# A change to a kernel

A Trainium2 kernel in raw Bass. Each change is traced through the code before it is run; then its result is given, and at the end why.

## The inputs

From the reference program:

~~~python
D_MODEL = 2048
BATCH = 1
SEQ = 512
DEPTH = 1
DEC_BATCH = 8
DEC_SEQ = 8
PAST_LEN = 4096
PAGE_SIZE = 128
MIX_WIDTH = D_MODEL
GLA_WIDTH = 3 * MIX_WIDTH // 8
ML_WIDTH = 3 * MIX_WIDTH // 8
S5_WIDTH = MIX_WIDTH - GLA_WIDTH - ML_WIDTH
GLA_HEADS = 6
GLA_DV = GLA_WIDTH // GLA_HEADS
GLA_DK = GLA_DV // 2
GLA_RANK = 16
GLA_TAU = 16.0
GLA_CHUNK = 16
ML_HEADS = 6
ML_DH = ML_WIDTH // ML_HEADS
ML_CHUNK = 64
S5_CH = 16
S5_GROUPS = S5_WIDTH // S5_CH
S5_P = 64
PEER_HEADS = 8
PEER_DQ = 256
N_KEYS = 128
N_EXPERTS = N_KEYS * N_KEYS
PEER_TOPK = 16
PEER_BLOCK = 64
NORM_EPS = 1e-6
IN_SPLITS = (GLA_HEADS * GLA_DK, GLA_HEADS * GLA_DK, GLA_WIDTH, GLA_WIDTH, GLA_RANK,
             ML_WIDTH, ML_WIDTH, ML_WIDTH, ML_WIDTH, ML_HEADS, ML_HEADS, S5_WIDTH)
IN_COLS = 2 * GLA_HEADS * GLA_DK + 2 * GLA_WIDTH + GLA_RANK + 4 * ML_WIDTH + 2 * ML_HEADS + S5_WIDTH
kernel_name = 'hymba_gla_mlstm_s5_peer_adaln_step'
~~~

The reference program's inputs, by name, type and shape:

~~~text
x_prompt: float32 [1, 512, 2048]
x_sample: float32 [8, 8, 2048]
state_gla: float32 [1, 8, 6, 64, 128]
state_mlstm_c: float32 [1, 8, 6, 128, 128]
state_mlstm_n: float32 [1, 8, 6, 128]
state_mlstm_m: float32 [1, 8, 6]
state_s5_re: float32 [1, 8, 32, 64]
state_s5_im: float32 [1, 8, 32, 64]
c_prompt: float32 [1, 2048]
c_sample: float32 [8, 2048]
w_ada: float32 [1, 2048, 12288]
b_ada: float32 [1, 12288]
norm_gain: float32 [1, 2, 2048]
w_in: float32 [1, 2048, 5916]
gla_w_gate_up: float32 [1, 16, 384]
gla_b_gate: float32 [1, 384]
gla_norm_gain: float32 [1, 768]
ml_b_igate: float32 [1, 6]
ml_b_fgate: float32 [1, 6]
ml_norm_gain: float32 [1, 768]
s5_lambda_re: float32 [1, 32, 64]
s5_lambda_im: float32 [1, 32, 64]
s5_log_dt: float32 [1, 32]
s5_b_re: float32 [1, 32, 64, 16]
s5_b_im: float32 [1, 32, 64, 16]
s5_c_re: float32 [1, 32, 16, 64]
s5_c_im: float32 [1, 32, 16, 64]
s5_d: float32 [1, 32, 16]
s5_w_glu: float32 [1, 512, 512]
s5_b_glu: float32 [1, 512]
s5_norm_gain: float32 [1, 512]
w_out: float32 [1, 2048, 2048]
peer_w_q: float32 [1, 2048, 2048]
peer_sub_keys: float32 [1, 8, 2, 128, 128]
peer_u: float32 [1, 16384, 2048]
peer_v: float32 [1, 16384, 2048]
final_gain: float32 [2048]
~~~

## The kernel

This version passes the check below. Parts that the changes do not touch are left out, as marked.

~~~python
from contextlib import ExitStack
import numpy as np
import concourse.bass as bass
from concourse import mybir
ALU = mybir.AluOpType
ACT = mybir.ActivationFunctionType
AX = mybir.AxisListType
F32 = mybir.dt.float32
F32R = mybir.dt.float32r
U32 = mybir.dt.uint32
I32 = mybir.dt.int32
P = 128
D = 2048
KC = D // P
NSEQ, SLEN = 8, 8
TP, TS = 512, NSEQ * SLEN
T = TP + TS
HALF = T // 2
NT = 5
# ... lines 20 to 26 left out
PH, NK, TOPK = 8, 128, 16
TBLK = 32
TD = 384
RND = 8
# ... lines 31 to 33 left out
WT = 256
NCOND = 1 + NSEQ
Z_GG, Z_MO, Z_SU, Z_GQ, Z_GK, Z_MQ, Z_MK, Z_N = 0, 6, 12, 16, 19, 22, 28, 34
V_NG1, V_NG2, V_FG, V_BADA, V_GG, V_MG, V_SG, V_BGLU, V_SD, V_BG, V_LRE, V_LIM, V_LDT, V_N = (
# ... lines 38 to 42 left out
class Chain:
    def __init__(self, eng, sem):
        self.eng, self.sem, self.n, self.loop = eng, sem, 0, None
# ... lines 46 to 51 left out
    def enter(self, i, per):
        self.loop, self.start, self.per = i * per, self.n, per
    def leave(self, count):
        assert self.n - self.start == self.per, (self.n - self.start, self.per)
        self.n, self.loop = self.start + self.per * count, None
def build(nc, a, o):
    ctx = ExitStack()
    with ctx:
        def sb(name, cols, dt=F32, rows=P):
            return ctx.enter_context(nc.sbuf_tensor(name, [rows, cols], dt))
        def sem(name):
            return ctx.enter_context(nc.semaphore(name))
        ident, ones, iota = sb("ident", P), sb("ones", P), sb("iota", P)
        vec = sb("vec", V_N)
        modT = sb("modT", 96 * NCOND)
        siluc = sb("siluc", KC * NCOND)
        scaleg = sb("scaleg", KC * NCOND)
# ... lines 69 to 76 left out
        rstd = sb("rstd", T)
        gate_tmp = sb("gate_tmp", TS)[:, :]
        attw = sb("attw", 4 * P + 2 * TS)
        ada_rows = sb("ada_rows", 2 * WT)
        silu32, fold9 = sb("silu32", KC * 32), sb("fold9", 16)
        AR = 46720
        arena_at = nc.sbuf_base
        arena = sb("arena", AR)
        def rounded(name, off, n):
            assert off + n <= AR
            return nc.alloc_sbuf_tensor_at(name, [P, n], F32R, offset=arena_at + 4 * off)
        def at(off, n, rows=P):
            assert off + n <= AR
            return arena[0:rows, off:off + n]
        HT, RING, ZF = 0, KC * T, KC * T + 2 * KC * WT
        MV = ZF + Z_N * T
        SM = MV + NT * 768
        GV = SM + 3 * T
        MO = ZF + Z_MO * T
# ... lines 96 to 101 stand in the diff
        sq = at(GV, 2 * T).rearrange("p (b t) -> p b t", t=T)
        gvT, mvT = (at(x, NT * 768).rearrange("p (n c) -> p n c", c=768) for x in (GV, MV))
        wsmall = at(GV + 2 * T, KC * 70).rearrange("p (c n) -> p c n", n=70)
        rows = at(SM, 3 * T).rearrange("p (r t) -> p r t", t=T)
        mixT = zF[:, 0:KC, :]
# ... lines 107 to 116 left out
        g_wgu = rstd[0:16, 0:384]
# ... lines 118 to 135 left out
        m_h = [zF[:, Z_MQ + h, :] for h in range(HEADS)]
        assert r2 + 516 + 2064 + 384 + 2048 <= RING
        def raw_head(c):
            return zF[:, Z_MQ + c - 6] if c >= 6 else zF[:, (Z_GK if c % 2 else Z_GQ) + c // 2]
        n_sq = at(0, 2 * T).rearrange("p (b t) -> p b t", t=T)
        n_rs = at(2 * T, 2 * T).rearrange("p (b t) -> p b t", t=T)
# ... lines 142 to 149 left out
        assert LATE + 10752 <= SM
# ... lines 151 to 156 left out
        s_rhos = at(MO + 2880, 72)
        s_rhosm = at(MO + 2952, 72)
        s_gl = zF[:, Z_SU:Z_SU + 4, :]
# ... lines 160 to 166 stand in the diff
        U0 = 2 * KC * T
        blk_raw = [at(U0 + 2 * D * s, D) for s in range(3)]
        blk_lo = [rounded(f"blk_lo{s}", U0 + 2 * D * s, D) for s in range(3)]
        blk_hi = [rounded(f"blk_hi{s}", U0 + 2 * D * s + D, D) for s in range(3)]
# ... lines 171 to 174 left out
        p_sc = at(C0, NT * 2 * PH * NK).rearrange("p (n c k) -> p n c k", n=NT, k=NK)
        R1 = C0 + NT * 2 * PH * NK
        p_keys = at(R1, 2 * PH * NK).rearrange("p (c n) -> p c n", n=NK)
# ... lines 178 to 196 left out
        stage = [at(C0 + s * NK * TBLK, NK * TBLK).rearrange("p (i t) -> p i t", t=TBLK) for s in range(2)]
# ... lines 198 to 213 left out
        xfin = at(10240, KC * T).rearrange("p (c t) -> p c t", t=T)
        sqf = at(26624, 2 * T).rearrange("p (b t) -> p b t", t=T)
        smp = at(28160, 4 * TS).rearrange("p (c b t) -> p c b t", c=4, t=SLEN)
        PS = ctx.enter_context(nc.psum_tensor("PS", [P, 4096], F32))
        def bank(n, lo=0, cols=512, rows_=P, base=0):
            return PS[base:base + rows_, 512 * n + lo:512 * n + lo + cols]
        def tail(pair):
            return bank(5, 192, TS) if pair == 1 else bank(1, TS * pair, TS)
        def flat(pair, cols=T):
            return PS[:, 1024 * pair:1024 * pair + cols]
        def split(pair):
            return PS[:, 1024 * pair:1024 * pair + 1024].rearrange("p (b t) -> p b t", b=2)[:, :, 0:HALF]
        def halves(ap):
            return ap.rearrange("p (b t) -> p b t", b=2)
        def seqs(ap):
            return ap.rearrange("p (b t) -> p b t", t=SLEN)
        gd = nc.dram_tensor("gate_scratch", (P, TD // TBLK, NK, TBLK), F32, kind="Internal").ap()
        ad = nc.dram_tensor("activation_scratch", (P, NK, T), F32, kind="Internal").ap()
        xd = nc.dram_tensor("x_scratch", (P, KC, T), F32, kind="Internal").ap()
        act_table = ad.rearrange("p i (t o) -> (p i t) o", o=1)
        v_table = a["peer_v"].rearrange("i p d -> (i p) d")
        cond_in, x_in, small_in = sem("cond_in"), sem("x_in"), sem("small_in")
        ring_in = [sem(f"ring{s}_in") for s in range(2)]
# ... lines 237 to 241 left out
        mod1_made = sem("mod1_made")
        ada_made, ada_out, ada_turned = sem("ada_made"), sem("ada_out"), sem("ada_turned")
        prod_made, prod_out = sem("prod_made"), sem("prod_out")
# ... lines 245 to 251 stand in the diff
                                                               sem("gla_sm"), sem("gla_att"), sem("gla_attw"))
        gla_oout, gla_kvs, gla_states = sem("gla_oout"), sem("gla_kvs"), sem("gla_states")
        ml_state_in = [sem(f"ml_state{k}_in") for k in range(2)]
# ... lines 255 to 262 left out
        hn_gate, hn_sq, hn_sum, hn_ms, hn_root, hn_out = (sem("hn_gate"), sem("hn_sq"), sem("hn_sum"), sem("hn_ms"),
                                                          sem("hn_root"), sem("hn_out"))
# ... lines 265 to 267 left out
        s5_exp, s5_dt, s5_sum = sem("s5_exp"), sem("s5_dt"), sem("s5_sum")
        gla_oatt, s5_ldt = sem("gla_oatt"), sem("s5_ldt")
        s5_bu, s5_buout, s5_h, s5_y, s5_yout = (sem("s5_bu"), sem("s5_buout"), sem("s5_h"), sem("s5_y"),
# ... lines 271 to 278 stand in the diff
        oh_made, g_made, g_out = sem("oh_made"), sem("g_made"), sem("g_out")
        g_saved = [sem(f"stage{k}_saved") for k in range(2)]
        blk_in = [sem(f"blk{k}_in") for k in range(3)]
# ... lines 282 to 286 left out
        ev_hi_made, ev_lo_made, co_made, co_hi_made, co_lo_made = (sem("ev_hi_made"), sem("ev_lo_made"), sem("co_made"),
                                                                   sem("co_hi_made"), sem("co_lo_made"))
        ev_made, vp_made, acc_made = sem("ev_made"), sem("vp_made"), sem("acc_made")
# ... lines 290 to 296 stand in the diff
        A_END = [16 * (1 + len([n for n in range(NQ, NB_ALL) if n % 3 == k])) for k in range(3)]
        def co_step(n):
            if n < RND:
# ... lines 300 to 305 left out
        TILES = ([("f", n) for n in F_TILES[0:5]] + [("v", n) for n in V_TILES[0:3]] + [("f", n) for n in F_TILES[5:14]]
# ... lines 307 to 311 left out
        Y_Z, Y_ADA, Y_OUT, Y_END = 16, 16 + len(TILES), 48 + len(TILES), 56 + len(TILES)
        def ring_fills(y):
            return 16 * (y // 2 + 1)
# ... lines 315 to 323 left out
        def _(sp):
            def spent(y):
# ... lines 326 to 329 left out
                if y < Y_OUT:
                    return ada_made, 16 + y - Y_ADA + 1
                return prod_made, 2 * (y - Y_OUT) + 2
            def load(y):
# ... lines 334 to 340 left out
                elif y < Y_OUT:
                    w = a["w_ada"][16 + y - Y_ADA]
                else:
                    w = a["w_out"][y - Y_OUT]
                sp.dma_start(ring[y % 2], w.rearrange("p (c n) -> p c n", c=KC)).then_inc(ring_in[y % 2], 16)
            sp.dma_start(siluc[:, :], a["cT"]).then_inc(cond_in, 16)
            sp.dma_start(vec[:, :], a["vecs"]).then_inc(small_in, 16)
            sp.dma_start(gbias[:, :], a["gate_bias"]).then_inc(small_in, 16)
            sp.dma_start(m0[:, :], a["m0"]).then_inc(small_in, 16)
            sp.dma_start(xT, a["xT"]).then_inc(x_in, 16)
# ... lines 351 to 353 left out
            for lo, n, dst in ((0, 16, 0), (16, 6, 32), (22, 6, 64)):
                sp.dma_start(wsmall[:, :, dst:dst + n],
# ... lines 356 to 359 left out
            for k in range(2):
                for g in range(2):
                    sp.dma_start(s_B[64 * g:64 * g + 64, k, :, 16 * g:16 * g + 16], a["s5_b"][k, g]).then_inc(s5_in, 16)
# ... lines 363 to 369 stand in the diff
                if h >= 2:
                    sp.wait_ge(ml_stored[h % 2], 64 * (h // 2))
                cs = m_Cs[:, h % 2]
                sp.dma_start(cs[:, :, 0:P], a["state_c"][:, h].rearrange("b k v -> k b v")).then_inc(ml_state_in[h % 2], 16)
                sp.dma_start(cs[:, :, P], a["state_n"][h], allow_slow_non_contiguous=True).then_inc(ml_state_in[h % 2], 16)
            def store_ml(h):
                sp.wait_ge(ml_head, h + 1)
                cs = m_Cs[:, h % 2]
                sp.dma_start(o["c_p"][h], m_C[:, 3, 0:P]).then_inc(ml_stored[h % 2], 16)
                sp.dma_start(o["n_p"][:, h:h + 1], m_C[:, 3, P:P + 1], allow_slow_non_contiguous=True).then_inc(ml_stored[h % 2], 16)
                sp.dma_start(o["c_s"][:, h].rearrange("b k v -> k b v"), cs[:, :, 0:P]).then_inc(ml_stored[h % 2], 16)
                sp.dma_start(o["n_s"][h], cs[:, :, P], allow_slow_non_contiguous=True).then_inc(ml_stored[h % 2], 16)
# ... lines 382 to 394 left out
            load(Y_OUT)
            load(Y_OUT + 1)
            for k in range(2):
                sp.wait_ge(ml_stored[k], 64 * HEADS // 2)
            sp.wait_ge(m_stored, 32)
# ... lines 400 to 413 stand in the diff
                load_block(a["w_q"][n], n, n)
            for n in range(3, NQ + 2):
                sp.wait_ge(blk_made, n - 2)
                load_block(a["w_q"][n] if n < NQ else a["peer_ut"][n - NQ], n, n % 3)
            with sp.Fori(0, (NB_ALL - NQ - 2) // 3) as i:
# ... lines 419 to 443 left out
            for k in range(3, UNITS):
                load_value(k)
                for q in range(2, NK // 4):
# ... lines 447 to 453 stand in the diff
            sp.wait_ge(y_out, 64)
        @block.gpsimd
        def _(pool):
# ... lines 457 to 459 left out
            pool.affine_select(out=ident[:, :], in_=ident[:, :], compare_op=ALU.not_equal, fill=1.0, base=0,
# ... lines 461 to 463 left out
            step(pool.tensor_tensor(fold9[:, 0:NCOND], ident[:, 0:NCOND], ident[:, 32:32 + NCOND], ALU.add))
            step(pool.tensor_tensor(fold9[:, 0:NCOND], fold9[:, 0:NCOND], ident[:, 64:64 + NCOND], ALU.add))
            step(pool.tensor_tensor(fold9[:, 0:NCOND], fold9[:, 0:NCOND], ident[:, 96:96 + NCOND], ALU.add))
            pool.iota(iota[:, :], [[1, P]], base=0, channel_multiplier=0,
# ... lines 468 to 474 left out
            def keep(ap, pattern, mult, fill=0.0, base=0):
                step(pool.affine_select(out=ap, in_=ap, compare_op=ALU.is_ge, fill=fill, base=base,
# ... lines 477 to 481 left out
            keep(seqs(scap[:, :]), [[-SLEN, NSEQ], [0, SLEN]], 1, -BIG)
# ... lines 483 to 507 left out
            for p in range(3):
                if p:
                    pool.wait_ge(gla_stored, 32 * p)
                pool.dma_start(g_S0, a["state_gla"].rearrange("b (p q) v -> p q b v", q=P)[p]).then_inc(gla_state_in, 16)
                pool.wait_ge(gla_states, p + 1)
                pool.dma_start(o["gla_p"].rearrange("(p q) v -> p q v", q=P)[p], g_S[:, 0, :]).then_inc(gla_stored, 16)
                pool.dma_start(o["gla_s"].rearrange("b (p q) v -> p q b v", q=P)[p], g_S0).then_inc(gla_stored, 16)
            pool.wait_ge(gla_stored, 96)
            pool.wait_ge(s5_stored, 32)
            for h in range(HEADS):
                cs = m_Cs[:, h % 2]
# ... lines 519 to 522 left out
                pool.tensor_copy(m_nbs, cs[:, :, P:P + 1].broadcast_to([P, NSEQ, P])).then_inc(ml_spread, 1)
                pool.wait_ge(ml_kw, h + 1)
                pool.tensor_tensor(m_kwm, m_kw[0:TS, 4:5, :].broadcast_to([TS, NSEQ, P]),
                                   segm[:, :].unsqueeze(2).broadcast_to([TS, NSEQ, P]), ALU.mult).then_inc(ml_spread, 1)
            pool.wait_ge(norm_made, 2)
            step(pool.iota(tcol[:, 0:1], [[0, 1]], base=TD, channel_multiplier=1, allow_small_or_imprecise_dtypes=True))
            for h in range(2):
                step(pool.iota(tcol[TS * h:TS * h + TS, 1:2], [[0, 1]], base=TP, channel_multiplier=1,
                               allow_small_or_imprecise_dtypes=True))
            pool.sem_inc(cols_made, 1)
            def act_column(k, s):
                dst, idx = ((act3, aidx3), (act4, aidx4))[k]
                pool.indirect_dma_start(out=dst[:, s:s + 1], out_offset=None, in_=act_table,
                                        in_offset=bass.IndirectOffsetOnAxis(ap=idx[:, s:s + 1], axis=0)
                                        ).then_inc(act_in[k], 16)
            def value_rows(s):
# ... lines 539 to 541 left out
                pool.indirect_dma_start(out=v_rows[s % ROWS], out_offset=None, in_=v_table,
                                        in_offset=bass.IndirectOffsetOnAxis(ap=idx, axis=0)
# ... lines 544 to 556 left out
        def _(act):
            step = Chain(act, act_step)
            def square_chunks(src, dst, n0):
                for c in range(KC):
# ... lines 561 to 566 stand in the diff
                        act.wait_ge(ada_made, i * 2 + (s + 1))
                        act.wait_ge(ada_turned, i * 2 + (s + 1))
                        act.activation(ada_rows[:, WT * s:WT * s + WT], bank(2 * s + 1, 0, WT),
                                       ACT.Copy).then_inc(ada_out, 1)
            def ada_tile_out(u):
                act.wait_ge(ada_made, 16 + u + 1)
                act.wait_ge(ada_turned, 16 + u + 1)
                act.activation(ada_rows[:, WT * (u % 2):WT * (u % 2) + WT], bank(3, 0, WT),
                               ACT.Copy).then_inc(ada_out, 1)
            def root(n0):
                act.wait_ge(ms_made, n0 + 1)
                act.activation(rstd[:, :], rstd[:, :], ACT.Sqrt).then_inc(root_made, 1)
# ... lines 579 to 582 left out
            act.activation(silu32[:, :].rearrange("p (c n) -> p c n", n=32)[:, :, 0:NCOND],
                           siluc[:, :].rearrange("p (c n) -> p c n", n=NCOND), ACT.Silu).then_inc(silu_made, 1)
            act.wait_ge(x_in, 16)
            square_chunks(xT, sq, 0)
# ... lines 587 to 589 left out
            act.wait_ge(small_in, 48)
            act.activation(s_par[:, 0], vec[:, V_LDT:V_LDT + 16], ACT.Exp).then_inc(s5_ldt, 1)
# ... lines 592 to 597 left out
            act.activation(rows[0:16, 0], PS[0:16, 3072:3072 + T], ACT.Copy).then_inc(small_out, 1)
            act.activation(rows[0:HEADS, 1], PS[32:32 + HEADS, 3072:3072 + T], ACT.Identity,
# ... lines 600 to 602 left out
            def s5_turned():
                for k in range(2):
                    act.wait_ge(s5_bt, k + 1)
                    act.activation(s_BT[:, k].rearrange("p q c -> p (q c)"), bank(2 + k), ACT.Copy).then_inc(s5_ready, 1)
# ... lines 607 to 621 left out
            def gla_keys():
                for n in range(NT):
                    nr = P if n < 4 else TS
                    act.wait_ge(gla_tr, n + 1)
                    act.activation(g_kd[0:nr, n, :], bank(2 + n, 0, 384, nr), ACT.Copy).then_inc(gla_ktok, 1)
            def gla_values(p):
                act.wait_ge(gla_oatt, NT * (p + 1))
                for hh, zc in ((0, Z_GQ), (1, Z_GK)):
                    step(act.activation(zF[:, zc + p, 0:TP], bank(4 + hh), ACT.Copy))
                    act.activation(zF[:, zc + p, TP:T], bank(2 + hh, 256, TS), ACT.Copy).then_inc(gla_oout, 1)
            def ml_logs():
                act.wait_ge(gla_stored, 96)
# ... lines 634 to 645 left out
            def job_out(job, u):
# ... lines 647 to 649 left out
                if kind == "f":
                    act.activation(zF[:, 2 * n + j // 2, HALF * (j % 2):HALF * (j % 2) + HALF], bank(job % 2, 0, HALF),
                                   ACT.Copy).then_inc(z_out, 1)
                else:
                    nr = P if j < 4 else TS
                    lo = WT * (n % 3)
                    act.activation((gvT if n < 3 else mvT)[0:nr, j, lo:lo + WT], bank(job % 2, 0, WT, nr),
                                   ACT.Copy).then_inc(z_out, 1)
            for u in range(len(TILES)):
                for job in range(FIRST[u], FIRST[u + 1]):
                    if job == FIRST[11]:
                        act.wait_ge(s5_yout, 20)
                    if job == FIRST[17] - 2:
                        act.wait_ge(gla_stored, 96)
# ... lines 664 to 680 left out
            for h in range(HEADS):
                act.wait_ge(ml_bc, h + 1)
                act.activation(m_E[:, 0:TP], bank(2), ACT.Copy)
                act.activation(m_E[:, TP:T], tail(1), ACT.Copy).then_inc(ml_floor, 1)
# ... lines 685 to 690 left out
            act.activation(zF[:, Z_GG:Z_GG + 6], zF[:, Z_GG:Z_GG + 6], ACT.Silu).then_inc(hn_gate, 1)
            act.activation(zF[:, Z_MO:Z_MO + 6], zF[:, Z_MO:Z_MO + 6], ACT.Sigmoid).then_inc(hn_gate, 1)
# ... lines 693 to 696 left out
            for c in range(12 + 1):
# ... lines 698 to 701 left out
                if c >= 1:
                    act.wait_ge(hn_ms, c)
                    act.activation(n_rs[:, (c - 1) % 2], n_rs[:, (c - 1) % 2], ACT.Sqrt).then_inc(hn_root, 1)
                    if c <= 8:
                        ada_tile_out(24 + c - 1)
            act.wait_ge(s5_yout, 20)
            act.activation(s_gl, s_gl, ACT.Gelu_apprx_tanh).then_inc(s5_gelu, 1)
# ... lines 709 to 718 stand in the diff
            act.wait_ge(norm_made, 2)
            act.activation(h_hi[:, :], h2T[:, :], ACT.Copy).then_inc(h_hi_made, 1)
            def high(n, k, fills):
                act.wait_ge(blk_in[k], fills)
                act.activation(blk_hi[k][:, :], blk_raw[k], ACT.Copy).then_inc(blk_hi_made, 1)
            def query_out(n, k):
                act.wait_ge(blk_made, n + 1)
                act.wait_ge(sc_made, n + 1)
                act.activation(p_qT[:, k, T:T + TS], split(k)[:, 1, HALF - TS:HALF], ACT.Copy)
                act.activation(halves(p_qT[:, k, 0:T]), split(k), ACT.Copy).then_inc(blk_out, 1)
            def gelu_out(n, k, uses):
                act.wait_ge(blk_made, n + 1)
                act.wait_ge(a_saved[k], uses)
                act.activation(halves(actv[:, k]), split(k), ACT.Gelu_apprx_tanh).then_inc(blk_out, 1)
            def save(n, k):
                act.wait_ge(blk_out, n + 4)
                act.dma_start(ad[:, n - NQ] if isinstance(n, int) else ad[:, bass.ds(n - NQ, 1), :].rearrange("p b t -> p (b t)"),
# ... lines 736 to 749 left out
            with act.Fori(0, NQ // 3) as i:
# ... lines 751 to 754 left out
            for n in range(NQ + 1, GB + 1):
# ... lines 756 to 761 left out
                if at_ == 0 and 0 <= t < 3:
                    act.wait_ge(sel_tr, t + 1)
                    act.activation(p_selT[:, :, P * t:P * t + P], bank(6, 0, 384).rearrange("p (r t) -> p r t", r=3),
                                   ACT.Copy).then_inc(sel_out, 1)
            with act.Fori(0, GL) as w:
                for u in range(16):
# ... lines 768 to 771 left out
                    act.activation(stage[k][:, :, 4 * (u % 8):4 * (u % 8) + 4].rearrange("p i t -> p t i"),
                                   bank(6 + u % 2).rearrange("p (t i) -> p t i", i=P), ACT.Copy).then_inc(g_out, 1)
# ... lines 774 to 792 left out
            def value_high(k):
# ... lines 794 to 796 left out
                act.activation(ev_hi[k % HIS][:, :], ev_raw[k % RAWS], ACT.Copy).then_inc(ev_hi_made, 1)
# ... lines 798 to 817 left out
            for c in range(KC):
                act.wait_ge(fin_made, c // 4 + 1)
                if c >= 2:
                    act.wait_ge(sq_used, 2 * KC + c - 1)
                act.activation(sqf[:, c % 2], xfin[:, c], ACT.Square).then_inc(sq_made, 1)
            root(2)
        @block.vector
        def _(dve):
            step = Chain(dve, dve_step)
            tt, ts, stt = dve.tensor_tensor, dve.tensor_scalar, dve.scalar_tensor_tensor
            mod = modT[:, :].rearrange("p (c n) -> p c n", n=NCOND)
            sc9 = scaleg[:, :].rearrange("p (c n) -> p c n", n=NCOND)
            def modulation(c0, n, at_, turns):
                dve.wait_ge(ada_turned, turns + 2)
                return tt(mod[:, c0:c0 + n], at_.rearrange("p (c n) -> p c n", n=NCOND),
                          vec[:, V_BADA + c0:V_BADA + c0 + n].unsqueeze(2).broadcast_to([P, n, NCOND]), ALU.add)
            def modulation_late(g):
                return modulation(32 + 16 * g, 16, bank(3, WT, 16 * NCOND), 16 + 8 * (g + 1))
            def inverse_root(n0, pair):
                dve.wait_ge(sq_used, KC * (n0 + 1))
                ts(rstd[:, :], flat(pair), 1.0 / D, EPS, ALU.mult, ALU.add).then_inc(ms_made, 1)
                dve.wait_ge(root_made, n0 + 1)
                step(dve.reciprocal(rstd[:, :], rstd[:, :]))
            def modulated(hT, src, gain, shift, scale):
                step(stt(sc9, mod[:, scale:scale + KC], 1.0,
                         vec[:, gain:gain + KC].unsqueeze(2).broadcast_to([P, KC, NCOND]), ALU.add, ALU.mult))
                step(tt(hT, src, rstd[:, :].unsqueeze(1).broadcast_to([P, KC, T]), ALU.mult))
                for c in range(KC):
                    ins = ts(hT[:, c, 0:TP], hT[:, c, 0:TP], sc9[:, c, 0:1], mod[:, shift + c, 0:1], ALU.mult, ALU.add)
                step(ins)
                hs = hT[:, :, TP:T].rearrange("p c (b t) -> p c b t", t=SLEN)
# ... lines 849 to 854 stand in the diff
            dve.wait_ge(small_in, 48)
            inverse_root(0, 3)
            ins = modulation(0, 32, bank(4, 0, 288), 16)
            step(ins)
            modulated(hT, xT, V_NG1, 0, 16).then_inc(norm_made, 1)
            dve.wait_ge(norm_made, 1)
            par = [s_par[:, k] for k in range(16)]
            lre, lim = vec[:, V_LRE:V_LRE + 16], vec[:, V_LIM:V_LIM + 16]
# ... lines 863 to 866 left out
            step(ts(par[11], par[11], ROUNDER, None, ALU.subtract))
            step(stt(par[12], par[11], -TWO_PI_HI, par[2], ALU.mult, ALU.add))
            step(stt(par[12], par[11], -TWO_PI_LO, par[12], ALU.mult, ALU.add))
# ... lines 870 to 872 left out
            step(tt(par[12], par[12], par[11], ALU.subtract))
# ... lines 874 to 882 left out
            step(ts(par[12], par[6], 1.0, None, ALU.subtract))
# ... lines 884 to 926 left out
            for i in range(20):
# ... lines 928 to 979 left out
                if sample:
                    step(dve.tensor_copy(s_hn[:, 0, 4 * q:4 * q + 4, :], s_h[:, 0, :, SLEN - 1:TS:SLEN]))
                    dve.tensor_copy(s_hn[:, 1, 4 * q:4 * q + 4, :], s_h[:, 1, :, SLEN - 1:TS:SLEN]).then_inc(s5_h, 1)
# ... lines 983 to 1019 left out
            for p in range(3):
                dve.wait_ge(gla_kv, p + 1)
                if p:
                    dve.wait_ge(gla_oatt, NT * p)
                    dve.wait_ge(gla_stored, 32 * p)
# ... lines 1025 to 1030 left out
                dve.wait_ge(gla_state_in, 16 * (p + 1))
                tt(g_S0m, g_S0, g_sc[:, 0, p, 16:24].unsqueeze(2).broadcast_to([P, NSEQ, P]), ALU.mult)
                dve.wait_ge(gla_ktok, NT)
                tt(g_kdm, g_kd[0:TS, 4:5, P * p:P * p + P].broadcast_to([TS, NSEQ, P]),
                   segm[:, :].unsqueeze(2).broadcast_to([TS, NSEQ, P]), ALU.mult).then_inc(gla_sm, 1)
# ... lines 1036 to 1047 left out
                tt(g_S0, g_S0, PS[:, 3072:4096].rearrange("p (n c) -> p n c", c=P), ALU.add).then_inc(gla_states, 1)
# ... lines 1049 to 1079 left out
            cols = bank(0, 0, 60).rearrange("p (k n h) -> p k n h", k=2, h=H6)
# ... lines 1081 to 1084 left out
            for h in range(HEADS):
                cs = m_Cs[:, h % 2]
# ... lines 1087 to 1107 left out
                for n in range(1, 4):
                    src = bank(7, 129 * n, 129) if n < 3 else bank(5, 0, 129)
                    step(stt(m_C[:, n], m_C[:, n - 1], m_dec[:, h, n:n + 1], src, ALU.mult, ALU.add))
                step(dve.tensor_copy(m_nb, m_C[:, 0:3, P:P + 1].broadcast_to([P, 3, P])))
# ... lines 1112 to 1119 left out
                stt(m_E[:, 0:TP], bank(2), -1.0, m_E[:, 0:TP], ALU.mult, ALU.max)
                step(stt(m_E[:, TP:T], tail(1), -1.0, m_E[:, TP:T], ALU.mult, ALU.max))
# ... lines 1122 to 1126 left out
                for b in range(NSEQ):
                    ins = stt(cs[:, b], cs[:, b], m_dec[:, h, 4 + b:5 + b], bank((4, 6, 7)[b // 3], 129 * (b % 3), 129),
                              ALU.mult, ALU.add)
                ins.then_inc(ml_head, 1)
            modulation_late(2).then_inc(mod1_made, 1)
            dve.wait_ge(hn_gate, 2)
            def head_out(c):
# ... lines 1134 to 1140 stand in the diff
                dve.wait_ge(hn_sum, c + 1)
                ts(n_rs[:, c % 2], flat(2 * (c % 2)), 1.0 / P, EPS, ALU.mult, ALU.add).then_inc(hn_ms, 1)
                if c:
# ... lines 1144 to 1146 left out
            dve.wait_ge(s5_gelu, 1)
            for m in range(4):
                dve.wait_ge(s5_sig, m + 1)
# ... lines 1150 to 1180 stand in the diff
            dve.wait_ge(h_hi_made, 1)
            tt(h_lo[:, :], h2T[:, :], h_hi[:, :].bitcast(F32), ALU.subtract).then_inc(h_lo_made, 1)
            def low(n, k):
                dve.wait_ge(blk_hi_made, n + 1)
                tt(blk_lo[k][:, :], blk_raw[k], blk_hi[k][:, :].bitcast(F32), ALU.subtract).then_inc(blk_lo_made, 1)
            def score_out(c):
                dve.wait_ge(sc_made, c + 4)
                cs = slice(c, c + 1) if isinstance(c, int) else bass.ds(c, 1)
                dve.tensor_copy(p_sc[:, 0:4, cs, :].rearrange("p n c k -> p n (c k)"),
                                bank(6).rearrange("p (n k) -> p n k", k=NK)).then_inc(sc_out, 1)
                dve.tensor_copy(p_sc[:, 4, cs, :].rearrange("p c k -> p (c k)"), bank(7, 0, NK)).then_inc(sc_out, 1)
            low(0, 0)
            low(1, 1)
            with dve.Fori(0, NQ // 3) as i:
# ... lines 1195 to 1204 left out
            dve.wait_ge(sc_out, 4 * PH + 2)
# ... lines 1206 to 1209 left out
            for n in range(NT):
                for c in range(2 * PH):
                    ins = best16(p_sv[:, c // 2, c % 2], p_siu[:, c], p_sc[:, n, c], p_rep[:, 0:NK])
# ... lines 1213 to 1225 left out
                tt(p_tv, p_tv, mx.unsqueeze(2).broadcast_to([P, PH, TOPK]), ALU.subtract).then_inc(soft_in, 1)
# ... lines 1227 to 1302 left out
            def coefficient_low(n):
                dve.wait_ge(co_hi_made, n + 1)
                tt(co_lo[n % COS][:, :], ag_acts[n // 4 % 2][:, TD * (n % 4):TD * (n % 4) + TD],
                   co_hi[n % COS][:, :].bitcast(F32), ALU.subtract).then_inc(co_lo_made, 1)
            def add_half(m):
                for c in range(RND):
# ... lines 1309 to 1312 left out
                    dst, src = acc[:, RND * (m % 2) + c], bank((c + 6) % 8, 0, TD)
                    ins = dve.tensor_copy(dst, src) if m < 2 else tt(dst, dst, src, ALU.add)
                    ins.then_inc(acc_made, 1)
            def add_rows(s):
# ... lines 1317 to 1321 left out
                dst = acc_rows[1] if s < 64 else acc_rows[0]
                dve.wait_ge(rows_in[s % ROWS], 16 * (s // ROWS + 1))
                if s in (0, 64):
                    ins = ts(dst, v_rows[s % ROWS], col, None, ALU.mult)
                else:
                    dve.wait_ge(rows_used, s)
                    ins = stt(dst, v_rows[s % ROWS], col, dst, ALU.mult, ALU.add)
# ... lines 1329 to 1336 left out
            for k in range(2, UNITS):
                value_low(k)
                for q in range(2, NK // 4):
                    if co_step(4 * q) - 2 == k:
                        coefficients(q)
                for n in range(3, NK):
                    if co_step(n) == k:
                        coefficient_low(n)
                if k % RND == 2 and k > RND:
                    add_half(k // RND - 1)
# ... lines 1347 to 1353 stand in the diff
            dve.wait_ge(acc_made, 2 * NK)
            for q in range(4):
                if q >= 2:
                    for c in range(4 * q, 4 * q + 4):
                        stt(xfin[:, c, 0:TD], acc[:, c], mod[:, 80 + c, 0:1], xfin[:, c, 0:TD], ALU.mult, ALU.add)
                dve.wait_ge(sp_turned, 4 * q + 4)
                ps = PS[:, 1024 * (q % 3):1024 * (q % 3) + 1024].rearrange("p (c t) -> p c t", c=4)
                step(tt(smp, ps[:, :, P:P + TS].rearrange("p c (b t) -> p c b t", t=SLEN),
                        mod[:, 80 + 4 * q:84 + 4 * q, 1:NCOND].unsqueeze(3).broadcast_to([P, 4, NSEQ, SLEN]), ALU.mult))
                for j in range(4):
                    c = 4 * q + j
                    stt(xfin[:, c, TD:TP], ps[:, j, 0:P], mod[:, 80 + c, 0:1], xfin[:, c, TD:TP], ALU.mult, ALU.add)
                tt(xfin[:, 4 * q:4 * q + 4, TP:T], xfin[:, 4 * q:4 * q + 4, TP:T],
                   smp.rearrange("p c b t -> p c (b t)"), ALU.add).then_inc(fin_made, 1)
                dve.wait_ge(fin_made, q + 1)
            inverse_root(2, 3)
            for c in range(KC):
                ins = stt(xfin[:, c], xfin[:, c], vec[:, V_FG + c:V_FG + c + 1], rstd[:, :], ALU.mult, ALU.mult)
                if c % 4 == 3:
                    ins.then_inc(y_made, 1)
        @block.tensor
        def _(pe):
            mm = pe.matmul
            def sum_squares(src, n0, pair):
                pe.wait_ge(consts_made, 3)
                for c in range(KC):
                    pe.wait_ge(sq_made, n0 * KC + c + 1)
                    for lo, w in ((0, TP), (TP, TS)):
                        ins = mm(flat(pair)[:, lo:lo + w], ones[:, :], src[:, c % 2, lo:lo + w],
# ... lines 1383 to 1395 left out
            def ada_tile(u):
# ... lines 1397 to 1401 left out
                if u < 32:
                    y = Y_ADA + u
                    pe.wait_ge(ring_in[y % 2], ring_fills(y))
# ... lines 1405 to 1409 left out
            with pe.Fori(0, 8) as i:
                for s in range(2):
                    pe.wait_ge(ring_in[s], i * 16 + 16)
# ... lines 1413 to 1419 left out
            for lo, w in ((0, TP), (TP, TS)):
                for c in range(KC):
                    ins = mm(PS[0:70, 3072 + lo:3072 + lo + w], wsmall[:, c, :], hT[:, c, lo:lo + w],
# ... lines 1423 to 1431 left out
            def s5_inputs(i):
# ... lines 1433 to 1436 left out
                for k in range(2):
                    for j in range(4):
                        r = slice(32 * j, 32 * j + 32)
                        ins = mm(bank(2 + j, P * k, w), s_BT[r, k, q], zF[r, Z_SU + q, lo:lo + w],
                                 start=True, stop=True)
                ins.then_inc(s5_bu, 1)
            def s5_outputs(i):
# ... lines 1444 to 1448 left out
                for j in range(4):
                    for k in range(2):
                        ins = mm(bank(6 + i % 2, 0, w, 32, 32 * j), s_CT[:, k, 4 * q + j, :], s_hs[i % 2][:, k, j, 0:w],
# ... lines 1452 to 1458 stand in the diff
                    for lo, w in ((0, TP), (TP, TS)):
                        ins = mm(flat(p + 1)[:, lo:lo + w], g_wgu[:, P * p:P * p + P], rows[0:16, 0, lo:lo + w],
# ... lines 1461 to 1482 left out
            def gla_scores(p, n):
# ... lines 1484 to 1486 left out
                for hh in range(2):
                    r = slice(GDK * hh, GDK * hh + GDK)
                    ins = mm(bank(2 + 4 * (n % 2) + hh, 0, w, w), zF[r, Z_GK + p, P * n:P * n + w], zF[r, Z_GQ + p, P * n:P * n + w],
# ... lines 1490 to 1551 left out
            for u in range(len(TILES)):
# ... lines 1553 to 1555 left out
                pe.wait_ge(ring_in[y % 2], ring_fills(y))
# ... lines 1557 to 1586 left out
            for h in range(HEADS):
# ... lines 1588 to 1621 left out
                for pair, vv, st in ((0, mvT[0:TS, 4, v], lambda b: m_Cs[:, h % 2, b, 0:P]),
# ... lines 1623 to 1625 left out
                    for b in range(NSEQ):
                        ins = mm(out[:, SLEN * b:SLEN * b + SLEN], st(b), m_qw[:, TP + SLEN * b:TP + SLEN * b + SLEN],
# ... lines 1628 to 1636 left out
            for c in range(12):
# ... lines 1638 to 1640 left out
                for lo, w in ((0, TP), (TP, TS)):
                    ins = mm(flat(2 * (c % 2))[:, lo:lo + w], ones[:, :], n_sq[:, c % 2, lo:lo + w], start=True, stop=True)
# ... lines 1643 to 1648 left out
            for m in range(4):
                for lo, w in ((0, TP), (TP, TS)):
                    for c in range(4):
                        ins = mm(flat(m)[:, lo:lo + w], s_wg[:, c, P * m:P * m + P], s_gl[:, c, lo:lo + w],
                                 start=c == 0, stop=c == 3)
                ins.then_inc(s5_glu, 1)
            pe.wait_ge(s5_sig, 5)
            for lo, w in ((0, TP), (TP, TS)):
# ... lines 1657 to 1679 stand in the diff
                hi = blk_hi[k][:, :].rearrange("p (c n) -> p c n", n=P)
                lo = blk_lo[k][:, :].rearrange("p (c n) -> p c n", n=P)
                for x in range(2):
                    cols = slice(HALF * x, HALF * x + HALF)
                    for c in range(KC):
                        mm(split(k)[:, x], hi[:, c], h_part[0][:, c, cols], start=c == 0, stop=False)
                        mm(split(k)[:, x], hi[:, c], h_part[1][:, c, cols], start=False, stop=False)
                        ins = mm(split(k)[:, x], lo[:, c], h_part[0][:, c, cols], start=False, stop=c == KC - 1)
# ... lines 1688 to 1691 left out
            def scores(c, k):
                pe.wait_ge(blk_out, c + 4)
                pe.wait_ge(sc_out, c * 2 + 2)
                keys = p_keys[:, c] if isinstance(c, int) else p_keys[:, bass.ds(c, 1), :].rearrange("p c k -> p (c k)")
                for n in range(4):
                    mm(bank(6, P * n, NK), p_qT[:, k, P * n:P * n + P], keys, start=True, stop=True)
                ins = mm(bank(7, 0, NK), p_qT[:, k, TP:T + TS], keys, start=True, stop=True)
                ins.then_inc(sc_made, 1)
            def turn_selection(n):
                pe.wait_ge(sel_made, n + 1)
                pe.wait_ge(sc_out, 4 * PH + 2)
# ... lines 1703 to 1706 left out
            with pe.Fori(0, NQ // 3) as i:
# ... lines 1708 to 1758 left out
            def turn_rows(c):
                slot = c % 12
                if c >= 12:
                    pe.wait_ge(fin_made, 1)
# ... lines 1763 to 1766 left out
            pe.wait_ge(acc_made, 2 * NK)
# ... lines 1768 to 1790 left out
    ins = {
        "cT": chunks(c.T).reshape(P, -1),
        "xT": chunks(x.T),
        "vecs": vecs(g["norm_gain"][0], g["norm_gain"][1], g["final_gain"], g["b_ada"], g["gla_norm_gain"],
                     g["ml_norm_gain"], g["s5_norm_gain"], g["s5_b_glu"], g["s5_d"], g["gla_b_gate"],
                     g["s5_lambda_re"], g["s5_lambda_im"], np.repeat(g["s5_log_dt"], S5P)),
# ... lines 1797 to 1838 left out
~~~

## The check

Each version is built for the chip and then run in the instruction-level simulator with its race detector on. The run must end, and the outputs must be finite and agree with the reference within bounds. A version can fail by a data race, a semaphore race, a deadlock, NaN or inf, wrong values, a read of memory that it has not written, or a refusal by the build. The simulator fills memory that was never written with NaN and refuses most reads of bytes that still belong to an earlier tile. The race detector takes semaphore waits and drains, with what follows from them, as order. Queue order serves between TensorE's matmuls and transposes, except in the row-tile case below; on another engine it does not order a compute instruction's write after an earlier compute instruction's read, whatever the distance. It also counts as data races, when nothing orders them, two engines on one PSUM bank and 32-partition quadrant, reads included; two matmuls from different row tiles of one tiling mode into one bank and quadrant; and two Pool instructions in which different Q7 cores both read or both write the same 16 partitions, the cores being counted from each operand's start partition. A wait on an engine's compute instruction covers its earlier compute instructions. Most reads of SBUF or PSUM bytes last written under another tensor's name are refused, padding included.

## Change 1, to the kernel above

~~~diff
--- before.py
+++ after.py
@@ -96,6 +96,7 @@
         LATE = ZF + Z_MQ * T
         LAST = ZF + (Z_N - 1) * T
         hT = at(HT, KC * T).rearrange("p (c t) -> p c t", t=T)
+        ring_flat = [at(RING + s * KC * WT, KC * WT) for s in range(2)]
         ring = [at(RING + s * KC * WT, KC * WT).rearrange("p (c n) -> p c n", c=KC) for s in range(2)]
         zF = at(ZF, Z_N * T).rearrange("p (c t) -> p c t", t=T)
         xT = at(ZF, KC * T).rearrange("p (c t) -> p c t", t=T)
@@ -160,7 +161,13 @@
         s_wg = at(ZF + (Z_GQ + 4) * T, 4 * 512).rearrange("p (c n) -> p c n", c=4)
         s_sg = at(ZF + (Z_GQ + 8) * T, 4 * T).rearrange("p (c t) -> p c t", t=T)
         xres = at(ZF + KC * T, KC * T).rearrange("p (c t) -> p c t", t=T)
-        sq2 = at(ZF, 2 * T).rearrange("p (b t) -> p b t", t=T)
+        sq2 = at(ZF + 32 * T, 2 * T).rearrange("p (b t) -> p b t", t=T)
+        mix_hi, mix_lo = rounded("mix_hi", HT, KC * T), rounded("mix_lo", ZF, KC * T)
+        mix_raw = nc.alloc_sbuf_tensor_at("mix_raw", [P, KC * T], F32, offset=arena_at + 4 * ZF)[:, :].rearrange(
+            "p (c t) -> p c t", t=T)
+        mix_part = [t[:, :].rearrange("p (c t) -> p c t", t=T) for t in (mix_hi, mix_lo)]
+        out_hi = [rounded(f"out_hi{s}", x, KC * WT) for s, x in enumerate((ZF + 32 * T, SM + 2 * T))]
+        out_lo = [rounded(f"out_lo{s}", RING + s * KC * WT, KC * WT) for s in range(2)]
         h2T = nc.alloc_sbuf_tensor_at("h2T", [P, KC * T], F32, offset=arena_at)
         h_hi, h_lo = rounded("h_hi", KC * T, KC * T), rounded("h_lo", 0, KC * T)
         h_part = [t[:, :].rearrange("p (c t) -> p c t", t=T) for t in (h_hi, h_lo)]
@@ -245,7 +252,7 @@
         wsmall_clear, wsmall_in, small_made, small_out = (sem("wsmall_clear"), sem("wsmall_in"), sem("small_made"),
                                                           sem("small_out"))
         z_made, z_out = sem("z_made"), sem("z_out")
-        gla_w_in, gla_state_in, gla_stored = sem("gla_w_in"), sem("gla_state_in"), sem("gla_stored")
+        gla_state_in, gla_stored = sem("gla_state_in"), sem("gla_stored")
         gla_lin, gla_ln, gla_dist, gla_exp, gla_kdec = (sem("gla_lin"), sem("gla_ln"), sem("gla_dist"),
                                                         sem("gla_exp"), sem("gla_kdec"))
         gla_tr, gla_ktok, gla_kv, gla_sm, gla_att, gla_attw = (sem("gla_tr"), sem("gla_ktok"), sem("gla_kv"),
@@ -271,8 +278,10 @@
                                                 sem("s5_yout"))
         s5_gelu, s5_glu, s5_sig, s5_mix, s5_stored = (sem("s5_gelu"), sem("s5_glu"), sem("s5_sig"), sem("s5_mix"),
                                                       sem("s5_stored"))
-        x_again, res_made, x_saved = sem("x_again"), sem("res_made"), sem("x_saved")
-        keys_in, sc_made, sc_out = sem("keys_in"), sem("sc_made"), sem("sc_out")
+        res_made, x_saved = sem("res_made"), sem("x_saved")
+        mix_hi_made, mix_lo_made, out_hi_made, out_lo_made = (sem("mix_hi_made"), sem("mix_lo_made"),
+                                                              sem("out_hi_made"), sem("out_lo_made"))
+        sc_made, sc_out = sem("sc_made"), sem("sc_out")
         h_hi_made, h_lo_made = sem("h_hi_made"), sem("h_lo_made")
         soft_in, soft_out = sem("soft_in"), sem("soft_out")
         sel_made, sel_tr, sel_out = sem("sel_made"), sem("sel_tr"), sem("sel_out")
@@ -290,7 +299,7 @@
         cols_made, idx_made, act_in = sem("cols_made"), sem("idx_made"), [sem(f"act{k}_in") for k in range(2)]
         rows_in = [sem(f"rows{k}_in") for k in range(ROWS)]
         rows_used, sp_turned = sem("rows_used"), sem("sp_turned")
-        x_back, fin_made, y_made, y_out = sem("x_back"), sem("fin_made"), sem("y_made"), sem("y_out")
+        fin_made, y_made, y_out = sem("fin_made"), sem("y_made"), sem("y_out")
         NQ, NB_ALL = KC, KC + NK
         TB = 9
         GB, GL = NQ + 2 + TB * NT, TD // (2 * TBLK)
@@ -363,7 +372,7 @@
                     sp.dma_start(s_CT[64 * g:64 * g + 64, k, :, 16 * g:16 * g + 16], a["s5_c"][k, g]).then_inc(s5_in, 16)
             sp.wait_ge(norm_made, 1)
             sp.dma_start(s_h0, a["s5_h0"]).then_inc(s5_in, 16)
-            sp.dma_start(g_wgu, a["w_gate_up"]).then_inc(gla_w_in, 16)
+            sp.dma_start(g_wgu, a["w_gate_up"]).then_inc(small_in, 16)
             for y in range(Y_Z + 2, Y_ADA + 2):
                 load(y)
             def load_ml(h):
@@ -400,14 +409,14 @@
             sp.wait_ge(hn_out, 12)
             sp.dma_start(s_wg, a["w_glu"].rearrange("p (c n) -> p c n", c=4)).then_inc(s5_in, 16)
             sp.wait_ge(s5_mix, 3)
-            sp.dma_start(xres, a["xT"]).then_inc(x_again, 16)
+            sp.dma_start(xres, a["xT"]).then_inc(x_in, 16)
             for y in range(Y_OUT + 2, Y_END):
                 load(y)
             sp.wait_ge(res_made, KC)
             sp.dma_start(xd, xres).then_inc(x_saved, 16)
             sp.wait_ge(x_saved, 16)
             sp.wait_ge(norm_made, 2)
-            sp.dma_start(p_keys, a["keysT"].rearrange("p (c n) -> p c n", n=NK)).then_inc(keys_in, 16)
+            sp.dma_start(p_keys, a["keysT"].rearrange("p (c n) -> p c n", n=NK)).then_inc(small_in, 16)
             def load_block(src, n, k):
                 sp.dma_start(blk_raw[k], src).then_inc(blk_in[k], 16)
             for n in range(3):
@@ -447,7 +456,7 @@
                     if co_step(4 * q - 5) + 4 == k:
                         load_factors(q)
             sp.wait_ge(rows_used, NSP)
-            sp.dma_start(xfin, xd).then_inc(x_back, 16)
+            sp.dma_start(xfin, xd).then_inc(x_in, 16)
             for q in range(4):
                 sp.wait_ge(y_made, q + 1)
                 sp.dma_start(o["yT"][:, 4 * q:4 * q + 4], xfin[:, 4 * q:4 * q + 4]).then_inc(y_out, 16)
@@ -561,6 +570,9 @@
                     if c >= 2:
                         act.wait_ge(sq_used, n0 * KC + c - 1)
                     act.activation(dst[:, c % 2], src[:, c], ACT.Square).then_inc(sq_made, 1)
+            def mix_high(cs):
+                for c in cs:
+                    act.activation(mix_part[0][:, c], mix_raw[:, c], ACT.Copy).then_inc(mix_hi_made, 1)
             def ada_first_out():
                 with act.Fori(0, 8) as i:
                     for s in range(2):
@@ -709,10 +721,25 @@
             for m in range(4):
                 act.wait_ge(s5_glu, m + 1)
                 act.activation(s_sg[:, m], flat(m), ACT.Sigmoid, bias=vec[:, V_BGLU + m:V_BGLU + m + 1]).then_inc(s5_sig, 1)
+                act.wait_ge(hn_out, 3 * m + 3)
+                mix_high(range(3 * m, 3 * m + 3))
             act.wait_ge(s5_mix, 1)
             act.activation(s_gl, s_sg, ACT.Square).then_inc(s5_sig, 1)
             act.wait_ge(s5_mix, 2)
             act.activation(rstd[:, :], rstd[:, :], ACT.Sqrt).then_inc(s5_sig, 1)
+            def out_high(t):
+                act.wait_ge(ring_in[(Y_OUT + t) % 2], ring_fills(Y_OUT + t))
+                if t >= 2:
+                    act.wait_ge(prod_made, 2 * (t - 2) + 2)
+                for q in range(4):
+                    cols = slice(1024 * q, 1024 * q + 1024)
+                    act.activation(out_hi[t % 2][:, cols], ring_flat[(Y_OUT + t) % 2][:, cols], ACT.Copy).then_inc(out_hi_made, 1)
+            out_high(0)
+            out_high(1)
+            act.wait_ge(s5_mix, 3)
+            mix_high(range(12, 16))
+            for t in range(2, 8):
+                out_high(t)
             act.wait_ge(res_made, KC)
             square_chunks(xres, sq2, 1)
             root(1)
@@ -849,6 +876,16 @@
                 wide = [P, KC, NSEQ, SLEN]
                 step(tt(hs, hs, sc9[:, :, 1:NCOND].unsqueeze(3).broadcast_to(wide), ALU.mult))
                 return tt(hs, hs, mod[:, shift:shift + KC, 1:NCOND].unsqueeze(3).broadcast_to(wide), ALU.add)
+            def mix_low(cs, n):
+                for k, c in enumerate(cs):
+                    dve.wait_ge(mix_hi_made, n + k + 1)
+                    tt(mix_part[1][:, c], mix_raw[:, c], mix_part[0][:, c].bitcast(F32), ALU.subtract).then_inc(mix_lo_made, 1)
+            def out_low(t):
+                for q in range(4):
+                    dve.wait_ge(out_hi_made, 4 * t + q + 1)
+                    cols = slice(1024 * q, 1024 * q + 1024)
+                    tt(out_lo[(Y_OUT + t) % 2][:, cols], ring_flat[(Y_OUT + t) % 2][:, cols], out_hi[t % 2][:, cols].bitcast(F32),
+                       ALU.subtract).then_inc(out_lo_made, 1)
             for places, n in ((prod_out, 4), (sc_out, 2)):
                 dve.sem_inc(places, n)
             dve.wait_ge(x_in, 16)
@@ -1134,7 +1171,7 @@
                 dve.wait_ge(hn_root, c + 1)
                 step(dve.reciprocal(n_rs[:, c % 2], n_rs[:, c % 2]))
                 step(stt(n_rs[:, c % 2], raw_head(c), vec[:, V_GG + c:V_GG + c + 1], n_rs[:, c % 2], ALU.mult, ALU.mult))
-                ins = tt(zF[:, c], n_rs[:, c % 2], zF[:, c], ALU.mult)
+                ins = tt(mix_raw[:, c], n_rs[:, c % 2], zF[:, c], ALU.mult)
                 ins.then_inc(hn_out, 1)
                 dve.wait_ge(hn_out, c + 1)
             for c in range(12):
@@ -1150,31 +1187,38 @@
                 ins = tt(s_sg[:, m], s_sg[:, m], s_gl[:, m], ALU.mult)
                 if m < 3:
                     step(ins)
+                    mix_low(range(3 * m, 3 * m + 3), 3 * m)
             ins.then_inc(s5_mix, 1)
+            mix_low(range(9, 12), 9)
             dve.wait_ge(s5_sum, 1)
             ts(rstd[:, :], flat(0), 1.0 / 512, EPS, ALU.mult, ALU.add).then_inc(s5_mix, 1)
             dve.wait_ge(s5_sig, 6)
             step(dve.reciprocal(rstd[:, :], rstd[:, :]))
             for m in range(4):
-                ins = stt(zF[:, Z_SU + m], s_sg[:, m], vec[:, V_SG + m:V_SG + m + 1], rstd[:, :], ALU.mult, ALU.mult)
+                ins = stt(mix_raw[:, Z_SU + m], s_sg[:, m], vec[:, V_SG + m:V_SG + m + 1], rstd[:, :], ALU.mult, ALU.mult)
                 if m < 3:
                     step(ins)
             ins.then_inc(s5_mix, 1)
-            dve.wait_ge(x_again, 16)
-            def residual(i, base, m, dst, chunk, gate_chunk):
-                xc = dst[:, bass.ds(chunk, 1), :].rearrange("p c t -> p (c t)")
-                gcol = modT[:, bass.ds((chunk + gate_chunk) * NCOND, NCOND)]
-                dve.wait_ge(prod_made, chunk + (base + 1))
-                step(tt(seqs(gate_tmp), seqs(flat(m)[:, TP:T]), gcol[:, 1:NCOND].unsqueeze(2).broadcast_to([P, NSEQ, SLEN]),
+            out_low(0)
+            mix_low(range(12, 16), 12)
+            out_low(1)
+            dve.wait_ge(x_in, 32)
+            def residual(chunk):
+                m = chunk % 2
+                xc, gcol = xres[:, chunk], mod[:, 32 + chunk]
+                pair = PS[:, 1024 * m:1024 * m + 1024].rearrange("p (b t) -> p b t", b=2)
+                dve.wait_ge(prod_made, chunk + 1)
+                step(tt(seqs(gate_tmp), seqs(pair[:, 1, 256:T - 256]), gcol[:, 1:NCOND].unsqueeze(2).broadcast_to([P, NSEQ, SLEN]),
                         ALU.mult))
-                stt(xc[:, 0:TP], flat(m)[:, 0:TP], gcol[:, 0:1], xc[:, 0:TP], ALU.mult, ALU.add).then_inc(prod_out, 1)
+                stt(halves(xc[:, 0:TP]), pair[:, :, 0:256], gcol[:, 0:1], halves(xc[:, 0:TP]), ALU.mult, ALU.add
+                    ).then_inc(prod_out, 1)
                 tt(xc[:, TP:T], xc[:, TP:T], gate_tmp, ALU.add).then_inc(res_made, 1)
                 dve.wait_ge(res_made, chunk + 1)
-            with dve.Fori(0, 8) as i:
-                step.enter(i, 2)
-                for m in range(2):
-                    residual(i, 0, m, xres, i * 2 + m, 32)
-            step.leave(8)
+            for t in range(8):
+                residual(2 * t)
+                residual(2 * t + 1)
+                if t < 6:
+                    out_low(t + 2)
             dve.wait_ge(prod_out, 16 + 4)
             inverse_root(1, 3)
             modulated(h2T[:, :].rearrange("p (c t) -> p c t", t=T), xres, V_NG2, 48, 64).then_inc(norm_made, 1)
@@ -1347,7 +1391,7 @@
                 while placed < NSP and rows_step(placed) == k:
                     add_rows(placed)
                     placed += 1
-            dve.wait_ge(x_back, 16)
+            dve.wait_ge(x_in, 48)
             for c in range(RND):
                 stt(xfin[:, c, 0:TD], acc[:, c], mod[:, 80 + c, 0:1], xfin[:, c, 0:TD], ALU.mult, ALU.add)
             add_half(2 * NK // RND - 1)
@@ -1452,7 +1496,7 @@
                                  start=k == 0, stop=k == 1)
                 ins.then_inc(s5_y, 1)
             def gla_gates():
-                pe.wait_ge(gla_w_in, 16)
+                pe.wait_ge(small_in, 64)
                 pe.wait_ge(masks_made, 1)
                 pe.wait_ge(s5_yout, 20)
                 for p in range(3):
@@ -1657,23 +1701,26 @@
                 for c in range(4):
                     ins = mm(flat(0)[:, lo:lo + w], ones[:, :], s_gl[:, c, lo:lo + w], start=c == 0, stop=c == 3)
             ins.then_inc(s5_sum, 1)
-            pe.wait_ge(s5_mix, 3)
-            pe.wait_ge(hn_out, 12)
+            pe.wait_ge(mix_lo_made, 16)
             with pe.Fori(0, 4) as i:
                 for x in range(2):
                     y = Y_OUT + x
-                    pe.wait_ge(ring_in[y % 2], i * 16 + ring_fills(y))
+                    pe.wait_ge(out_lo_made, i * 8 + (4 * x + 4))
+                    hi, lo = (t[:, :].rearrange("p (c n) -> p c n", c=KC) for t in (out_hi[x], out_lo[y % 2]))
                     for m in range(2):
                         pe.wait_ge(prod_out, i * 4 + (2 * x + m + 3))
-                        for lo, w in ((0, TP), (TP, TS)):
+                        for b in range(2):
+                            out, cols = bank(2 * m + b, 0, (256, T - 256)[b]), slice(256 * b, (256, T)[b])
                             for c in range(KC):
-                                ins = mm(flat(m)[:, lo:lo + w], ring[y % 2][:, c, P * m:P * m + P], mixT[:, c, lo:lo + w],
-                                         start=c == 0, stop=c == KC - 1)
+                                wc = slice(P * m, P * m + P)
+                                mm(out, hi[:, c, wc], mix_part[0][:, c, cols], start=c == 0, stop=False)
+                                mm(out, hi[:, c, wc], mix_part[1][:, c, cols], start=False, stop=False)
+                                ins = mm(out, lo[:, c, wc], mix_part[0][:, c, cols], start=False, stop=c == KC - 1)
                         ins.then_inc(prod_made, 1)
             sum_squares(sq2, 1, 3)
             pe.wait_ge(h_hi_made, 1)
             pe.wait_ge(h_lo_made, 1)
-            pe.wait_ge(keys_in, 16)
+            pe.wait_ge(small_in, 80)
             def block_product(n, k, between=None):
                 pe.wait_ge(blk_lo_made, n + 1)
                 pe.wait_ge(blk_out, n + 1)
~~~

### Trace

1. The diff, in order:
- New views: `ring_flat`; `sq2` moved to ZF+32T; `mix_hi` at HT; `mix_lo` and `mix_raw` at ZF; `out_hi` at ZF+32T and SM+2T; `out_lo` over the two ring slots.
- Semaphores: `gla_w_in`, `x_again`, `keys_in`, `x_back` go, with their loads moved to `small_in` and `x_in`. Four new ones count the splits.
- SP: four loads increment the merged semaphores.
- ACT: `mix_high`, `out_high`.
- DVE: `mix_low`, `out_low`; head and S5 results go to `mix_raw`; `residual` is unrolled with a 256/320 column split.
- PE: three products per chunk from rounded operands, banks 0 to 3; waits renamed.

2. Layout in words. T=576, RING=9216, ZF=17408, MV=36992, SM=40832, GV=42560. `mix_hi` is 0..9216. `mix_raw` and `mix_lo` are 17408..26624, `xres` 26624..35840, `out_hi0` 35840..39936, `out_hi1` 41984..46080 (below AR=46720), `out_lo` 9216..17408, and `sq2` 35840..36992. Live operands of the product do not overlap. No space is added, and four semaphores replace four.

3. Does `mix_hi` hit live head-norm buffers? `n_sq` is 0..1152 and `n_rs` 1152..2304, under chunks 0 to 3. ACT writes them after `s5_glu`>=1. SP loads `s_wg` only after `hn_out`>=12, and the GLU matmul needs that load (its wait is in unprinted lines). Even the printed `hn_out`>=3 for m=0 would be too weak alone. ACT's later sign, `s5_sig` after the `s5_glu` wait, follows the load. The mLSTM stores from the low arena are waited for by SP (`ml_stored`) before the same load. Closed, subject to that unprinted load wait.

4. Names on the mix. `head_out` reads the gate in `zF[:, c]` and writes the same bytes as `mix_raw`. ACT reads `mix_raw`; DVE reads `mix_raw` and writes `mix_lo` in place, chunk by chunk. Chunks 12..15: `s_gl` receives ACT's square of `s_sg` and is read by PE; DVE passes `s5_sum`>=1 before writing `mix_raw`. ACT waits `s5_mix`>=3 before rounding them. Every byte read as `mix_raw` was last written under that name. In place is elementwise at equal addresses, and fp32 `tensor_tensor` has no 2-port mode by the Trainium skill's VectorE page, so no half-split hazard arises.

5. `mix_hi_made` counts: m=0 gives 3, m=3 gives 12, the last call 16. `mix_low` waits 1..3, 4..6, 7..9, then 10..12, then 13..16. Is `ins` still the multiply when `ins.then_inc(s5_mix, 1)` runs? `mix_low` binds nothing outer, and m=3 skips it. `s5_mix` 1 is sent before `mix_low(9..11)`. ACT performs its m=3 rounding before its `s5_mix` wait, needing `s5_glu` 4 and `hn_out` 12. No cycle.

6. Weight tiles. t=0,1: ACT waits the ring fill, writes `out_hi` 0 and 1 in four quarters of 1024. Both regions hold late mLSTM or value data (`mvT`, `gvT`, `rows`) already consumed: ACT is past `s5_mix` 2, which follows all heads. t=2: SP loads after `prod_made`>=2; ACT waits the new fill and `prod_made`>=2, so PE has finished with `out_hi0` and DVE's read lies behind PE's `out_lo_made` wait. t=7: `prod_made`>=12, tile 5 done. DVE waits 4t+q+1 per quarter; PE waits i*8+4x+4 = 4t+4, i.e. 4, 8, 20 at t=4, and 32 at t=7. `ring_flat` is written by DMA under the arena and read under it; the next DMA comes after PE read `out_lo`. Either parity of Y_OUT works, since `out_lo` follows y%2 and `out_hi` follows t%2=x.

7. Could the pipeline lock? DVE order: `out_low(0)`, `mix_low(12..15)`, `out_low(1)`, `x_in`>=32, residuals 0, 1, `out_low(2)`. ACT order: high 0, high 1, mix 12..15, high 2. `out_low(0)` needs only count 4. PE starts tile 0 at mix 16 and low 4; tile 1 needs 8, already made. High 2 needs `prod_made` 2, made from tile 0 with `prod_out` thresholds 3 and 4, preloaded. PE tile 1 waits `prod_out` 5, given by residual 0. Tile 7: `out_low(7)` follows residuals 10 and 11 (t=5), high 7 needs `prod_made` 12, ready. It flows to the end.

8. PSUM. Groups go to bank 2m with 256 columns and bank 2m+1 with 320, each its own bank, one `start` and one `stop`. Bank 3 columns 256..320 are new; `modulation_late` reads bank 3 from column 256. The `modulation_late(3)` call is not printed, but nothing stands between the product and `modulated`, and blocks later fill that bank; late(2) precedes the head norm. No printed read follows the product. DVE's `prod_out` increment is on the read of both banks, the tail read having been waited by `step`. Only PE and DVE meet there, in opposite pairs. S5 sum in banks 0 and 1 was read before `mix_lo_made` reaches 16.

9. Indices: tokens 256..575 are in the second bank, so samples 512..575 are columns 256..319: `pair[:, 1, 256:T - 256]`. The first 512 are `pair[:, :, 0:256]`, matched by `halves(xc[:, 0:TP])`. `mod[:, 32 + chunk]` equals the old column. One PSUM input per instruction. `gate_tmp` reuse waits `res_made`. Removing `enter`/`leave` leaves plain static counts.

10. Merged semaphores. `x_in`: 16, then 32 after `s5_mix` 3, then 48 after `rows_used`; each waiter is behind its own level before the next load. `small_in`: 48, then 64 after `norm_made` 1. ACT's wait for 48 might still be pending then. Could the fourth load meet it in place of one of the three? No: DVE waited for 48 before `norm_made` 1, so all three precede the fourth. PE's 64 precedes the keys' 80, which waits `norm_made` 2.

11. Afterwards: `sq2` overwrites `out_hi0` after `res_made` 16, which follows `prod_made` 16. `h2T` overwrites `mix_hi`, and `h_hi` overwrites `out_lo`, both later. The block DMAs over `mix_lo` wait `norm_made` 2. The split drops only the low-by-low product, a small error, and all matmul operands are rounded fp32r written under their own names.

12. The riskiest access is `out_low` in the ring slot, closed by `out_hi_made` per quarter and SP's `prod_made` wait; next the early `mix_hi` writes over head-norm buffers. Nothing printed fails; doubt remains on unprinted lifetimes near SM and bank 3. The forecast is a pass.

Verdict before the run: it passes the check (chance of passing: 83 in 100).

### Result

The version passed the check. It also gave the right result on a Trainium2 chip.

## Why change 1 passed

A near version failed with a data race:

~~~text
RaceCondition: Single-core race (core 0)
WRITE(arena) without proper synchronization with prior op READ(out_lo1_55) which is PE instruction #3894, but this WRITE is only synchronized with PE instructions through #3891. The current op is SDMA packets on HWDGE queue of SP (qSPDynamicHW) engines 0,1,2,3,4,5,6,7,8,9,10,11,12,13,14,15 (#131 on engine 0).
Prior Instruction I-15193 :  PE Matmult out=[dt.float32@PS_set:[[4096, 128], [1, 256]]] in=[dt.float32r@mix_hi_49_set:[[9216, 128], [1, 256]], dt.float32r@out_lo1_55_set:[[4096, 128], [1, 128]]] start_tensor_calc=False stop_tensor_calc=False tile_size=(128, 128) tile_position=(0, 0) 
[cut]
~~~

From that version to this one:

~~~diff
--- before.py
+++ after.py
@@ -734,5 +734,5 @@
                 for q in range(4):
                     cols = slice(1024 * q, 1024 * q + 1024)
-                    act.activation(out_hi[t % 2][:, cols], ring_flat[t % 2][:, cols], ACT.Copy).then_inc(out_hi_made, 1)
+                    act.activation(out_hi[t % 2][:, cols], ring_flat[(Y_OUT + t) % 2][:, cols], ACT.Copy).then_inc(out_hi_made, 1)
             out_high(0)
             out_high(1)
@@ -885,5 +885,5 @@
                     dve.wait_ge(out_hi_made, 4 * t + q + 1)
                     cols = slice(1024 * q, 1024 * q + 1024)
-                    tt(out_lo[t % 2][:, cols], ring_flat[t % 2][:, cols], out_hi[t % 2][:, cols].bitcast(F32),
+                    tt(out_lo[(Y_OUT + t) % 2][:, cols], ring_flat[(Y_OUT + t) % 2][:, cols], out_hi[t % 2][:, cols].bitcast(F32),
                        ALU.subtract).then_inc(out_lo_made, 1)
             for places, n in ((prod_out, 4), (sc_out, 2)):
@@ -1707,5 +1707,5 @@
                     y = Y_OUT + x
                     pe.wait_ge(out_lo_made, i * 8 + (4 * x + 4))
-                    hi, lo = (t[x][:, :].rearrange("p (c n) -> p c n", c=KC) for t in (out_hi, out_lo))
+                    hi, lo = (t[:, :].rearrange("p (c n) -> p c n", c=KC) for t in (out_hi[x], out_lo[y % 2]))
                     for m in range(2):
                         pe.wait_ge(prod_out, i * 4 + (2 * x + m + 3))
~~~

The easiest place to break is the ring slot of a weight tile. SP loads tile y into `ring[y % 2]`, with `y = Y_OUT + t`. The passing version reads `ring_flat[(Y_OUT + t) % 2]`, writes the low part in place into `out_lo[(Y_OUT + t) % 2]`, and PE reads `out_lo[y % 2]`. The next DMA into a slot is released by `prod_made` at `2 * (y - Y_OUT) + 2`, the count of the tile whose low part lies in that slot.

The near version used `t % 2` in all three places. This differs only when `Y_OUT` is odd, which its failure implies, since the value of `len(TILES)` is not printed. ACT then waited on one slot's load and read the other slot. PE read `out_lo1` for odd t, while tile Y_OUT + 2 goes to slot 1 once tile t=0 is done. The message gives an SP DMA `WRITE(arena)` against `READ(out_lo1_55)`, ordered with PE only through #3891, not #3894. The load is likely that of Y_OUT + 2; the message does not name it.

The deciding rule, from the code and the message, is that a DMA overwrite needs a wait covering the last PE read of those same bytes. The high parts may stay on `t % 2`, because no load targets them and `out_high` waits `prod_made` at `2 * (t - 2) + 2`.

The trace in hindsight. The forecast was right. Step 6 decided it: "`out_lo` follows y%2 and `out_hi` follows t%2=x", with PE waits of 4, 8, 20 and 32 recounted correctly. It said either parity works, which is true of this version; the near run shows parity mattered for `t % 2`. Step 3 rested on an unprinted PE wait for the `s_wg` load, and step 8 left `modulation_late(3)` open because its call is not printed; step 6 relied on the partly printed `load` and `spent`. The simulator pass settles these for the checker, and the chip run gave the right result.

To carry over. When a split is written in place over a double-buffered load slot, check that the load, the in-place writer, the reader and the release count all pick the slot from the same index, including an odd starting offset.
